# A change to a kernel

A Trainium2 kernel in Tile for eight cores. Each change is traced through the code before it is run; then its result is given, and at the end why.

## The inputs

From the reference program:

~~~python
D_MODEL = 1024
BATCH = 1
SEQ = 512
DEPTH = 2
N_A = DEPTH // 2
N_B = DEPTH - N_A
N_HEADS = 16
HEAD_DIM = D_MODEL // N_HEADS
CONV_W = 3
D_FF = 2816
Q_BLOCK = 128
EPS = 1e-6
kernel_name = "yoco_shortconv_fox_hybrid"
_drawn_inputs = setup_float32
def setup_float32(seed: int = 0) -> dict:
    key = jax.random.key(0)
    ks = jax.random.split(key, 17)
    f32 = jnp.float32
    out_scale = (2 * DEPTH) ** -0.5
    def nrm(k, shape, scale):
        return jax.random.normal(k, shape, f32) * scale
    def gain(k, shape):
        return 1.0 + 0.02 * jax.random.normal(k, shape, f32)
    x = nrm(ks[0], (BATCH, SEQ, D_MODEL), 1.0)
    attn_norm = gain(ks[1], (DEPTH, D_MODEL))
    ffn_norm = gain(ks[2], (DEPTH, D_MODEL))
    a_w_in = nrm(ks[3], (N_A, D_MODEL, 3 * D_MODEL), D_MODEL ** -0.5)
    a_conv = nrm(ks[4], (N_A, CONV_W, D_MODEL), CONV_W ** -0.5)
    a_w_out = nrm(ks[5], (N_A, D_MODEL, D_MODEL), out_scale * D_MODEL ** -0.5)
    kv_norm = gain(ks[6], (D_MODEL,))
    w_kvf = jnp.concatenate([
        nrm(ks[7], (D_MODEL, 2 * D_MODEL), D_MODEL ** -0.5),
        nrm(ks[8], (D_MODEL, N_HEADS), 0.1 * D_MODEL ** -0.5),
    ], axis=1)
    b_f = jax.random.uniform(ks[9], (N_HEADS,), f32, 1.0, 6.0)
    k_norm = gain(ks[10], (HEAD_DIM,))
    b_w_qg = nrm(ks[11], (N_B, D_MODEL, 2 * D_MODEL), D_MODEL ** -0.5)
    q_norm = gain(ks[12], (N_B, HEAD_DIM))
    b_w_out = nrm(ks[13], (N_B, D_MODEL, D_MODEL), out_scale * D_MODEL ** -0.5)
    ffn_w_up = nrm(ks[14], (DEPTH, D_MODEL, 2 * D_FF), D_MODEL ** -0.5)
    ffn_conv = nrm(ks[15], (DEPTH, CONV_W, D_FF), CONV_W ** -0.5)
    ffn_w_down = nrm(ks[16], (DEPTH, D_FF, D_MODEL), out_scale * D_FF ** -0.5)
    return {"x": x, "attn_norm": attn_norm, "ffn_norm": ffn_norm,
            "a_w_in": a_w_in, "a_conv": a_conv, "a_w_out": a_w_out,
            "kv_norm": kv_norm, "w_kvf": w_kvf, "b_f": b_f, "k_norm": k_norm,
            "b_w_qg": b_w_qg, "q_norm": q_norm, "b_w_out": b_w_out,
            "ffn_w_up": ffn_w_up, "ffn_conv": ffn_conv, "ffn_w_down": ffn_w_down}
def setup_float32(seed=0):
    import zlib
    import numpy as np
    out = dict(_drawn_inputs(seed))
    spreads = {}
    factors = {'attn_norm': 3.323,
     'ffn_norm': 5.113,
     'kv_norm': 25.968,
     'k_norm': 24.21,
     'q_norm': 29.185}
    for name, (base, spread) in spreads.items():
        noise = np.random.default_rng([zlib.crc32(name.encode()), seed]).standard_normal(out[name].shape)
        drawn = base * np.exp(spread * noise) if base else spread * noise
        out[name] = __import__('jax').numpy.asarray(drawn.astype(out[name].dtype))
    for name, factor in factors.items():
        out[name] = (out[name] * factor).astype(out[name].dtype)
    return out
def setup_inputs():
    return {k: jnp.asarray(v).astype(jnp.bfloat16) for k, v in setup_float32(0).items()}
~~~

## The kernel

This version passes the check below.

~~~python
import concourse.bass as bass
from concourse import mybir
F32 = mybir.dt.float32
F16 = mybir.dt.float16
BF16 = mybir.dt.bfloat16
ACT = mybir.ActivationFunctionType
OP = mybir.AluOpType
AX = mybir.AxisListType
P = 128
S = 512
D = 1024
K = 8
C = 2
CS = S // C
NB = S // P
BC = CS // P
DFF = 2816
HF = DFF // 8
JT = [118, 117, 117]
EPS = 1e-6
NEG = -1e30
QR = 66
ALL = ("core_a", "core_b", "hbm")
GROUPS = [list(range(8))]
ORDER = [
    32, 0, 15, 4, 21, 22, 25, 35, 27, 37, 36, 23, 29, 17, 26, 38, 1, 5, 28, 33, 30, 31, 39, 34,
    18, 2, 6, 16, 3, 7, 24, 19, 9, 20, 10, 13, 40, 11, 14, 124, 12, 8, 41, 42, 43, 44, 58, 59,
    60, 46, 61, 45, 62, 64, 262, 47, 63, 48, 50, 65, 66, 49, 67, 51, 52, 56, 54, 263, 68, 55, 264, 70,
    73, 57, 69, 72, 228, 71, 231, 53, 232, 230, 233, 229, 265, 227, 226, 74, 75, 77, 87, 78, 79, 76, 80, 81,
    86, 82, 83, 84, 96, 85, 89, 97, 90, 88, 91, 98, 92, 99, 93, 94, 95, 100, 102, 104, 101, 103, 105, 106,
    107, 108, 109, 112, 111, 110, 115, 132, 127, 118, 128, 113, 129, 146, 114, 119, 130, 133, 120, 131, 121, 125, 122, 123,
    134, 147, 126, 148, 135, 149, 136, 156, 137, 166, 138, 167, 150, 181, 139, 158, 151, 159, 168, 172, 140, 152, 160, 141,
    142, 144, 153, 143, 161, 169, 171, 145, 240, 170, 238, 235, 162, 237, 241, 239, 157, 154, 173, 155, 183, 116, 174, 117,
    221, 163, 184, 182, 175, 164, 191, 176, 165, 219, 177, 185, 212, 223, 192, 178, 186, 215, 213, 193, 187, 179, 194, 242,
    188, 222, 198, 208, 204, 195, 180, 205, 189, 243, 214, 196, 217, 190, 207, 236, 224, 197, 225, 244, 220, 216, 218, 234,
    209, 199, 201, 252, 200, 245, 247, 246, 206, 253, 248, 203, 210, 202, 249, 254, 211, 250, 251, 267, 268, 269, 271, 270,
    257, 255, 258, 272, 266, 256, 259, 295, 285, 260, 273, 275, 261, 274, 284, 278, 276, 277, 354, 293, 279, 355, 283, 280,
    357, 294, 287, 353, 296, 298, 356, 288, 308, 286, 307, 289, 281, 301, 282, 316, 297, 358, 302, 317, 299, 303, 300, 306,
    290, 373, 359, 371, 310, 304, 382, 291, 292, 305, 360, 311, 362, 312, 361, 309, 363, 370, 369, 398, 380, 364, 381, 365,
    366, 313, 383, 395, 319, 374, 314, 385, 318, 322, 396, 367, 375, 388, 368, 323, 376, 315, 384, 389, 329, 372, 386, 390,
    405, 336, 320, 387, 377, 406, 330, 394, 321, 339, 399, 379, 391, 378, 335, 393, 324, 327, 340, 400, 397, 326, 392, 328,
    401, 346, 325, 337, 407, 402, 347, 338, 409, 331, 404, 408, 403, 341, 410, 344, 332, 343, 412, 333, 345, 342, 428, 334,
    413, 418, 348, 430, 411, 419, 429, 415, 349, 420, 431, 417, 414, 433, 350, 416, 432, 351, 421, 434, 352, 439, 436, 441,
    440, 438, 435, 442, 422, 437, 450, 423, 443, 425, 444, 426, 424, 427, 447, 451, 448, 449, 446, 452, 445, 454, 456, 453,
    457, 458, 542, 459, 455, 543, 460, 462, 461, 478, 472, 463, 473, 465, 464, 474, 497, 468, 475, 469, 487, 476, 470, 471,
    499, 477, 500, 507, 489, 501, 490, 488, 508, 502, 509, 491, 503, 479, 498, 492, 480, 493, 510, 481, 522, 494, 511, 504,
    482, 523, 495, 524, 496, 505, 525, 512, 506, 483, 526, 484, 527, 544, 514, 513, 528, 485, 515, 486, 545, 529, 516, 532,
    517, 530, 518, 533, 534, 531, 519, 535, 552, 520, 553, 536, 521, 537, 554, 539, 538, 546, 555, 540, 547, 556, 541, 558,
    564, 557, 548, 559, 549, 565, 550, 560, 566, 561, 466, 562, 567, 467, 568, 551, 563, 569,
]
class Tile_:
    def __init__(self, make, shape, dt, psum=False, tag=None, bufs=0, real=None):
        self.make, self.shape, self.dt, self.psum = make, list(shape), dt, psum
        self.tag, self.bufs, self.real = tag, bufs, real
        self.ops = []
    def get(self):
        if self.real is None:
            self.real = self.make()
        return self.real
    def __getitem__(self, ix):
        return Ref(self, [], None)[ix]
class Ref:
    def __init__(self, tile, chain, box):
        self.tile, self.chain, self.box = tile, chain, box
    def __getitem__(self, ix):
        box = self.box
        if box is None:
            ixs = ix if isinstance(ix, tuple) else (ix,)
            full = all(isinstance(i, slice) and i == slice(None) for i in ixs)
            if not full:
                box = []
                for d, n in enumerate(self.tile.shape):
                    i = ixs[d] if d < len(ixs) else slice(None)
                    if isinstance(i, slice):
                        lo, hi, st = i.indices(n)
                        box.append((lo, hi, st))
                    else:
                        box.append((i, i + 1, 1))
        return Ref(self.tile, self.chain + [("__getitem__", (ix,), {})], box)
    def _add(self, name, *a, **k):
        return Ref(self.tile, self.chain + [(name, a, k)], self.box)
    def rearrange(self, *a, **k):
        return self._add("rearrange", *a, **k)
    def unsqueeze(self, *a):
        return self._add("unsqueeze", *a)
    def to_broadcast(self, *a):
        return self._add("to_broadcast", *a)
    def bitcast(self, *a):
        return self._add("bitcast", *a)
    def real(self):
        o = self.tile.get()
        for name, a, k in self.chain:
            o = getattr(o, name)(*a, **k)
        return o
    def region(self):
        return self.box or [(0, n, 1) for n in self.tile.shape]
    def parts(self):
        lo, hi, st = self.region()[0]
        return len(range(lo, hi, st))
    def cols(self):
        n = 1
        for lo, hi, st in self.region()[1:]:
            n *= len(range(lo, hi, st))
        return n
def _real(v):
    return v.real() if isinstance(v, Ref) else v
def _overlap(a, b):
    for (lo, hi, st), (lo2, hi2, st2) in zip(a, b):
        if hi <= lo2 or hi2 <= lo:
            return False
        if st == st2 and st > 1 and (lo - lo2) % st:
            return False
    return True
class Op_:
    def __init__(self, eng, fn, reads, writes, dur, lat, kind=None, dma=0.0):
        self.eng, self.fn, self.reads, self.writes = eng, fn, reads, writes
        self.dur, self.lat, self.kind, self.dma = dur, lat, kind, dma
        self.deps, self.outs, self.n, self.prio = {}, [], 0, 0.0
        self.tiles = []
        for r in reads + writes:
            if r.tile not in self.tiles:
                self.tiles.append(r.tile)
class Rec:
    def __init__(self):
        self.ops, self.hist, self.tags = [], {}, {}
    def add(self, op, after=()):
        last = self.ops[-1] if self.ops else None
        if (
            op.kind == "mm" and last is not None and last.kind == "mm"
            and (op.join or last.n_mm < 8 and last.writes[0].tile is op.writes[0].tile and not op.fresh)
        ):
            self._deps(op, last)
            fn0, fn1 = last.fn, op.fn
            last.fn = lambda: (fn0(), fn1())
            last.reads += op.reads
            last.writes += op.writes
            last.dur += op.dur
            last.n_mm += 1
            for t in op.tiles:
                if t not in last.tiles:
                    last.tiles.append(t)
                    if not t.ops and t.tag:
                        self.tags.setdefault(t.tag, []).append(t)
                    t.ops.append(last)
            return last
        self._deps(op, op)
        for a in after:
            op.deps[a] = None
        self.ops.append(op)
        for t in op.tiles:
            if not t.ops and t.tag:
                self.tags.setdefault(t.tag, []).append(t)
            t.ops.append(op)
        return op
    def _deps(self, op, into):
        for ref, wr in [(r, False) for r in op.reads] + [(r, True) for r in op.writes]:
            reg = ref.region()
            for o, box, w in self.hist.get(id(ref.tile), ()):
                if (w or wr) and o is not into and _overlap(reg, box):
                    l = o.lat if w else 0.05
                    into.deps[o] = max(into.deps.get(o, 0.0), l)
        for ref, wr in [(r, False) for r in op.reads] + [(r, True) for r in op.writes]:
            self.hist.setdefault(id(ref.tile), []).append((into, ref.region(), wr))
    def run(self):
        ops = self.ops
        assert sorted(ORDER) == list(range(len(ops)))
        at = {ops[i]: n for n, i in enumerate(ORDER)}
        for o in ops:
            assert all(at[d] < at[o] for d in o.deps)
        for i in ORDER:
            ops[i].fn()
class Eng:
    def __init__(self, rec, name, eng, is32):
        self.rec, self.name, self.eng, self.is32 = rec, name, eng, is32
    def __getattr__(self, meth):
        def call(*a, **k):
            return self._call(meth, a, k)
        return call
    def _call(self, meth, a, k):
        extra_r = k.pop("also_reads", [])
        extra_w = k.pop("also_writes", [])
        after = k.pop("after", ())
        fresh = k.pop("fresh", False)
        run = k.pop("run", 512)
        join = k.pop("join", False)
        a = list(a)
        writes, reads = [], []
        for i, v in enumerate(a):
            if isinstance(v, Ref):
                (writes if i == 0 else reads).append(v)
        for n, v in k.items():
            if isinstance(v, Ref):
                (writes if n in ("out", "accum_out") else reads).append(v)
        if meth == "tensor_tensor_reduce":
            r = a[7]
            reads.remove(r)
            writes.append(r)
        f = getattr(self.eng, meth)
        def fn():
            return f(*[_real(v) for v in a], **{n: _real(v) for n, v in k.items()})
        dur, lat, kind, dma = self._cost(meth, a, k, reads, writes, run)
        op = Op_(self.name, fn, reads + extra_r, writes + extra_w, dur, lat, kind, dma)
        op.n_mm = 1
        op.fresh = fresh
        op.join = join
        return self.rec.add(op, after)
    def _cost(self, meth, a, k, reads, writes, run):
        w = writes[0] if writes else None
        n = max([r.cols() for r in reads + writes], default=1)
        if meth == "dma_start":
            nb = 2 * w.cols() * w.parts() if w is not None else 2 * n * 128
            return 0.45, 1.7, "d", max(0.02, nb / 360e3 * (512.0 / min(run, 512)))
        if self.name == "T":
            c = w.cols() if meth == "transpose" else reads[1].cols()
            f = 4 if reads[0].tile.dt in self.is32 else 1
            return max(c, 56) * f / 1960.0, 0.25, "mm", 0.0
        if self.name == "V":
            s = 0.065 if not any(r.tile.psum for r in reads) else 0.09
            wide = any(r.tile.dt in self.is32 for r in reads + writes)
            ptr = sum(1 for v in a[2:] if isinstance(v, Ref)) * 0.03
            if meth == "memset":
                return 0.03 + n / 4000.0, 0.15, None, 0.0
            if meth in ("tensor_scalar", "tensor_copy"):
                return s + ptr + n / (960.0 * (1 if wide and any(r.tile.psum for r in reads) else 2 if wide else 2 if any(r.tile.psum for r in reads) else 3.7)), 0.16, None, 0.0
            if meth == "tensor_tensor" and not wide:
                return s + n / 1920.0, 0.16, None, 0.0
            return s + ptr + n / 960.0, 0.16, None, 0.0
        if self.name == "A":
            if meth.startswith("preload"):
                return 1.3, 0.05, "p", 0.0
            return 0.1 + n * 0.00083 + 0.09 * sum(isinstance(k.get(x), Ref) for x in ("scale", "bias")), 0.18, None, 0.0
        if self.name == "G":
            if meth == "memset":
                return 0.05 + n / 2000.0, 0.15, None, 0.0
            if meth == "tensor_tensor":
                return 0.36 + 0.16 * n if n <= 8 else 0.3 + n / 700.0, 0.2, None, 0.0
            return 0.25 + n / 400.0, 0.2, None, 0.0
        return 0.1, 0.1, None, 0.0
def input_shard_spec():
    return {
        "ffn_norm": (None, ALL),
        "a_conv": (None, None, ALL),
        "a_w_out": (None, None, ALL),
        "b_f": (ALL,),
        "b_w_out": (None, None, ALL),
        "ffn_conv": (None, None, ALL),
        "ffn_w_down": (None, None, ALL),
    }
def kernel(tc, ins, outs):
    nc = tc.nc
    with (
        tc.sbuf_pool(name="const", bufs=1) as cp,
        tc.sbuf_pool(name="work", bufs=2) as wp,
        tc.psum_pool(name="psum", bufs=1) as pp,
        nc.allow_non_contiguous_dma(reason="small per-channel vectors"),
    ):
        bufs, slots = {}, {}
        def xbuf(name, slot, shape, dt):
            if slot not in slots:
                slots[slot] = Tile_(None, shape, dt, real=cp.tile(shape, dt, name=slot, tag=slot))
            bufs[name] = slots[slot]
        for c in range(C):
            for n, slot in {"xn": "g1", "bu": "g0", "x1": "g1", "x2": "g2", "o": "g0", "x3": "g1"}.items():
                xbuf("%s_%d" % (n, c), "%s_%d" % (slot, c), [P, K, CS], F16)
            for n in ("s1", "s2", "s3"):
                xbuf("%s_%d" % (n, c), "%s_%d" % (n, c), [P, K, BC], F32)
            for l in range(2):
                for j in range(3):
                    xbuf("h%d_%d_%d" % (l, c, j), "h_%d_%d" % (c, j), [P, K, CS], F16)
        for t in range(NB):
            c, b = divmod(t, BC)
            flat = slots["g2_%d" % c].real[:].rearrange("p k s -> p (k s)")[:, b * D:(b + 1) * D]
            bufs["y_%d" % t] = Tile_(None, [P, K, P], BF16, real=flat.rearrange("p (k s) -> p k s", k=K).bitcast(BF16))
        names = list(bufs)
        with tc.collective(replica_groups=GROUPS, shared_outs=[s_.real[:] for s_ in slots.values()], sems=len(names)) as cc:
            sem = dict(zip(names, cc.sems))
            with tc.manual_schedule():
                rec = Rec()
                body(tc, nc, ins, outs, cp, wp, pp, cc, bufs, sem, rec)
                rec.run()
def body(tc, nc, ins, outs, cp, wp, pp, cc, bufs, sem, rec):
    V, A, G, T, Y = (
        Eng(rec, n, e, {F32}) for n, e in zip("VAGTY", (nc.vector, nc.scalar, nc.gpsimd, nc.tensor, nc.sync))
    )
    out = outs[0]
    tbl = Tile_(None, [1, 1], F32)
    def ct(shape, dt, name):
        return Tile_(None, shape, dt, real=cp.tile(shape, dt, name=name, tag=name))
    def wt(shape, dt, tag, bufs=2):
        return Tile_(lambda: wp.tile(shape, dt, name=tag, tag=tag, bufs=bufs), shape, dt, tag=tag, bufs=bufs)
    def pt_(shape, dt, tag, bufs):
        return Tile_(lambda: pp.tile(shape, dt, name=tag, tag=tag, bufs=bufs), shape, dt, psum=True, tag=tag, bufs=bufs)
    def mm():
        return pt_([P, 512], F32, "mm", 3)
    def mst():
        return pt_([P, 512], F32, "st", 2)
    def tp(dt=F16):
        return pt_([P, 1024 if dt != F32 else 512], dt, "tp", 2)
    sm = Tile_(None, [P, 512], F32, psum=True, real=pp.tile([P, 512], F32, name="sm", tag="sm", bufs=1))
    x = ins["x"][0]
    TS = CS // K
    pa = nc.scalar.partition_id()
    xr = ct([C * TS, D], BF16, "xr")
    xd = ()
    for c in range(C):
        xd = [A.dma_start(out=xr[c * TS:(c + 1) * TS, :], in_=x[bass.ds(pa * TS + c * CS, TS), :], after=xd)]
    g_bc = ct([C * TS, D], BF16, "g_bc")
    xd = A.dma_start(out=g_bc[:], in_=ins["attn_norm"][0:1, :].to_broadcast([C * TS, D]), after=xd)
    A.preload_act_table(ACT.Silu, also_writes=[tbl[:]], after=[xd])
    vr = ct([16, P], BF16, "vr")
    pid = nc.sync.partition_id()
    yd = ()
    wi = ct([P, K, 3 * P], BF16, "wi")
    for i in (1, 2, 0):
        yd = [Y.dma_start(
            out=wi[:, :, i * P:(i + 1) * P],
            in_=ins["a_w_in"][0, :, bass.ds(pid * P + i * D, P)].rearrange("(k p) c -> p k c", p=P),
            run=256,
            after=yd,
        )]
    yd = [Y.dma_start(out=vr[0:3, :], in_=ins["a_conv"][0], after=yd)]
    an_r = ct([8, P], BF16, "an_r")
    Y.dma_start(out=an_r[:], in_=ins["attn_norm"][1].rearrange("(k p) -> k p", p=P), after=yd)
    x_own = ct([P, NB, P], BF16, "x_own")
    w_out = ct([P, K, P], BF16, "w_out")
    Y.dma_start(out=vr[3:5, :], in_=ins["ffn_norm"][:], after=yd)
    Y.dma_start(out=vr[5:13, :], in_=ins["kv_norm"].rearrange("(k p) -> k p", p=P), after=yd)
    fc_r = ct([6, HF], BF16, "fc_r")
    Y.dma_start(out=fc_r[:], in_=ins["ffn_conv"].rearrange("l w h -> (l w) h"), after=yd)
    qk_r = ct([2, 64], BF16, "qk_r")
    w_up = [ct([P, K, 2, HF], BF16, "w_up%d" % l) for l in range(2)]
    w_dn = [ct([118, K, 3, P], BF16, "w_dn%d" % l) for l in range(2)]
    wb = ct([P, K, 514], F16, "wb")
    wb_raw = wb[:].bitcast(BF16)
    wb_out = ct([P, K, P], BF16, "wb_out")
    bf_bc = ct([P, 2], BF16, "bf_bc")
    def load_up(l, i, after=()):
        Y.dma_start(
            after=after,
            out=w_up[l][:, :, i, :],
            in_=ins["ffn_w_up"][l, :, bass.ds(pid * HF + i * DFF, HF)].rearrange("(k p) c -> p k c", p=P),
        )
    def load_dn(l):
        src = ins["ffn_w_down"][l].rearrange("(r h) c -> r (h c)", r=K)
        Y.dma_start(
            out=w_dn[l][0:117, :, :, :].rearrange("p r j c -> p r (j c)"),
            in_=src[:, 0:117 * 3 * P].rearrange("r (p f) -> p r f", f=3 * P),
        )
        Y.dma_start(after=yd if l == 0 else (), out=w_dn[l][117:118, :, 0, :], in_=src[:, 351 * P:352 * P].rearrange("r (o c) -> o r c", o=1))
    qg = ins["b_w_qg"][0]
    kv = ins["w_kvf"]
    WBP = ((0, qg, 0, P), (P, kv, 0, P), (2 * P, kv, D, P), (3 * P, qg, D, P), (4 * P, kv, 2 * D, 2))
    def load_wb(i):
        o, src, base, n = WBP[i]
        Y.dma_start(out=wb_raw[:, :, o:o + n], in_=src[:, bass.ds(pid * n + base, n)].rearrange("(k p) c -> p k c", p=P), run=2 * n)
    def load_small():
        Y.dma_start(out=qk_r[0:1, :], in_=ins["q_norm"][0:1, :], after=yd)
        Y.dma_start(out=qk_r[1:2, :], in_=ins["k_norm"][:].unsqueeze(0), after=yd)
        Y.dma_start(out=bf_bc[:], in_=ins["b_f"][:].unsqueeze(0).to_broadcast([P, 2]), after=yd)
    load_small()
    def later_up(l, i):
        return (lambda: w_up[l][0:1, 0, i, 0:1], lambda: load_up(l, i))
    def later_dn(l):
        return (lambda: w_dn[l][:, 0, 0, 0:1], lambda: load_dn(l))
    def later_wb(i, more=lambda: None):
        o = WBP[i][0]
        return (lambda: wb_raw[0:1, 0, o:o + 1], lambda: (load_wb(i), more()))
    later_wo = (
        lambda: wb_out[0:1, 0, 0:1],
        lambda: Y.dma_start(out=wb_out[:], in_=ins["b_w_out"][0].rearrange("(k p) c -> p k c", p=P), run=256),
    )
    first = (
        (lambda: w_out[0:1, 0, 0:1],
         lambda: Y.dma_start(out=w_out[:], in_=ins["a_w_out"][0].rearrange("(k p) c -> p k c", p=P), run=256)),
        (lambda: x_own[0:1, 0, 0:1],
         lambda: Y.dma_start(out=x_own[:], in_=x[:, bass.ds(pid * P, P)].rearrange("(t p) c -> p t c", p=P), run=256)),
        later_up(0, 0),
    )
    prefetch = {
        "xn_1": first, "bu_0": [later_up(0, 1)], "s1_0": [later_dn(0)],
        "s1_1": [later_wb(1, lambda: load_wb(4)), later_wb(0)], "h0_0_0": [later_wb(2), later_wb(3)],
        "q_0": [later_wo], "q_1": [later_up(1, 0)], "q_2": [later_up(1, 1)], "q_3": [later_dn(1)],
    }
    def fetch(name, op):
        for g, load in prefetch.get(name, ()):
            G.memset(g(), 0.0, after=[op])
            load()
    def gather(name, src, parts=P):
        d = bufs[name]
        def fn():
            dr = d[:].real()
            inc = cc.remote_dma_broadcast_einops(dr[0:parts], src.real(), remote_sem=sem[name], repeat="R p f -> S p R f")
            cc.wait_inc(sem[name], inc, acquire=[dr])
        wide = 2 if src.tile.dt == F32 else 1
        op = Op_("G", fn, [src], [d[:]], 0.05, 0.45, "x", max(0.02, src.parts() * src.cols() * 16 * wide / 360e3))
        fetch(name, rec.add(op))
    id32 = ct([P, P], F32, "id32")
    G.memset(id32[:], 1.0)
    G.affine_select(out=id32[:], in_=id32[:], pattern=[[-1, P]], compare_op=OP.is_equal, fill=0.0, base=0, channel_multiplier=1)
    warm = ct([P, 512], BF16, "warm")
    V.memset(warm[:], 0.0)
    mhalf = ct([P, 4], F32, "mhalf")
    V.memset(mhalf[:], -0.5)
    idb = ct([P, P], BF16, "idb")
    V.tensor_copy(idb[:], id32[:])
    id16 = ct([P, P], F16, "id16")
    V.tensor_copy(id16[:], id32[:])
    ones32 = ct([P, P], F32, "ones32")
    V.memset(ones32[:], 1.0)
    onesb = ct([P, 1], BF16, "onesb")
    V.memset(onesb[:], 1.0)
    tri = ct([P, P], F32, "tri")
    G.memset(tri[:], 1.0)
    G.affine_select(out=tri[:], in_=tri[:], pattern=[[1, P]], compare_op=OP.is_ge, fill=0.0, base=0, channel_multiplier=-1)
    mask = ct([P, P], BF16, "mask")
    G.memset(mask[:], 0.0)
    G.affine_select(out=mask[:], in_=mask[:], pattern=[[-1, P]], compare_op=OP.is_ge, fill=NEG, base=0, channel_multiplier=1)
    ch = ct([P, 2 + S], F16, "ch")
    V.memset(ch[:, 0:2], 0.0)
    a_sb = [[ct([P, 2 + S], F16, "a%d_%d" % (l, j)) for j in range(3)] for l in range(2)]
    for l in range(2):
        for j in range(3):
            V.memset(a_sb[l][j][:, 0:2], 0.0)
    nat = [ct([P, 4, QR], F16, "nat%d" % t) for t in range(NB)]
    for t in range(NB):
        V.memset(nat[t][:, 0:2, 64:66], 16.0)
    gcol = ct([QR, 1], F32, "gcol")
    V.memset(gcol[64:66, :], 1.0)
    def warm_at(op):
        w = mm()
        T.matmul(w[:], warm[:, 0:P], warm[:], start=True, stop=True, after=[op])
    def warm_pe(n):
        w = mst()
        for _ in range(n):
            T.matmul(w[:], warm[:, 0:P], warm[:], start=True, stop=True)
    warm_pe(12)
    NT = C * TS
    junk = wt([NT, D], BF16, "junk", 1)
    ss = ct([NT, 1], F32, "ss")
    A.activation(junk[:], xr[:], ACT.Square, accum_out=ss[:])
    t1x = ct([NT, 1], F32, "t1x")
    V.tensor_scalar(t1x[:], ss[:], 1.0 / D, EPS, OP.mult, OP.add)
    rx = ct([NT, 1], F32, "rx")
    rop = G.tensor_tensor(rx[:], t1x[:], mhalf[0:NT, 0:1], OP.pow)
    xgn = ct([NT, D], F16, "xgn")
    V.tensor_tensor(xgn[:], xr[:], g_bc[:], OP.mult)
    xn = ct([NT, D], F16, "xn")
    pt = tp(F16)
    for z in range(2):
        V.tensor_scalar(xn[:, z * 512:(z + 1) * 512], xgn[:, z * 512:(z + 1) * 512], rx[:], None, OP.mult)
    for k in range(K):
        T.transpose(pt[:, k * NT:(k + 1) * NT], xn[:, k * P:(k + 1) * P], id16[0:NT, 0:NT])
    for c in range(C):
        xs = ct([P, CS], F16, "xs%d" % c)
        src = pt[:, 0:K * NT].rearrange("p (k c s) -> p k c s", k=K, c=C)[:, :, c, :]
        dst = xs[:].rearrange("p (k s) -> p k s", k=K)
        (A.copy if c else V.tensor_copy)(dst, src)
        gather("xn_%d" % c, xs[:])
    for _ in range(10):
        warm_at(rop)
    def conv_(dst, src, w, lo, n, parts):
        t0 = wt([P, CS], F16, "cv0")
        A.activation(t0[0:parts, 0:n], src[0:parts, lo:lo + n], ACT.Identity, scale=w[0])
        t1 = wt([P, CS], F32, "cv1")
        V.scalar_tensor_tensor(t1[0:parts, 0:n], src[0:parts, lo + 1:lo + 1 + n], w[1], t0[0:parts, 0:n], OP.mult, OP.add)
        V.scalar_tensor_tensor(dst, src[0:parts, lo + 2:lo + 2 + n], w[2], t1[0:parts, 0:n], OP.mult, OP.add)
    def in_mm(c, i):
        p_ = mm()
        for k in range(K):
            T.matmul(
                p_[:, 0:CS].rearrange("p (r s) -> p r s", r=8), wi[:, k, i * P:(i + 1) * P],
                bufs["xn_%d" % c][:, :, k * TS:(k + 1) * TS], start=k == 0, stop=k == K - 1,
            )
        return p_
    vrf = ct([P, 13], F32, "vrf")
    anf = ct([P, 8], F32, "anf")
    fcf = ct([P, 3, 6], F32, "fcf")
    xres = ct([P, S], F32, "xres")
    resg = ct([P, S], F32, "resg")
    def vectors():
        pt = tp(BF16)
        T.transpose(pt[:, 0:13], vr[0:13, :], idb[0:13, 0:13])
        T.transpose(pt[:, 48:56], an_r[:], idb[0:8, 0:8])
        for j in range(3):
            T.transpose(pt[0:JT[j], 16 + 8 * j:22 + 8 * j], fc_r[:, j::3], idb[0:6, 0:6])
        V.tensor_copy(vrf[:], pt[:, 0:13])
        for j in range(3):
            V.tensor_copy(fcf[0:JT[j], j, :], pt[0:JT[j], 16 + 8 * j:22 + 8 * j])
        V.tensor_copy(anf[:], pt[:, 48:56])
    vectors()
    for c in range(C):
        pc = in_mm(c, 1)
        ph = in_mm(c, 2)
        pb = in_mm(c, 0)
        c_sb = wt([P, CS], F32, "c_sb")
        A.copy(c_sb[:], pc[:, 0:CS])
        V.tensor_tensor(ch[:, 2 + c * CS:2 + (c + 1) * CS], ph[:, 0:CS], c_sb[:], OP.mult)
        u = wt([P, CS], F32, "u")
        conv_(u[:], ch, [vrf[:, i:i + 1] for i in range(3)], c * CS, CS, P)
        bu = wt([P, CS], F16, "bu")
        V.tensor_tensor(bu[:], pb[:, 0:CS], u[:], OP.mult)
        gather("bu_%d" % c, bu[:])
    pt = tp(BF16)
    for t in range(NB):
        T.transpose(pt[:, t * P:(t + 1) * P], x_own[:, t, :], idb[:])
    A.copy(xres[:], pt[:, 0:S])
    A.activation(resg[:], pt[:, 0:S], ACT.Identity, scale=vrf[:, 3:4])
    def out_mm(c, w, name):
        p_ = sm[:, 256:512]
        for k in range(K):
            T.matmul(p_, w[:, k, :], bufs[name][:, k, :], start=k == 0, stop=k == K - 1, fresh=k == 0)
        return p_
    def send_x(c, p_, name, res, resg_, g, dst):
        cs = slice(c * CS, (c + 1) * CS)
        p_ = p_ if isinstance(p_, Ref) else p_[:, 0:CS]
        xg = wt([P, CS], F16, "xg")
        if g is None:
            xop = V.tensor_tensor(xg[:], p_, res[:, cs], OP.add)
        else:
            xop = V.scalar_tensor_tensor(xg[:], p_, g, resg_[:, cs], OP.mult, OP.add)
        gather(name, xg[:])
        V.tensor_tensor(dst[:, cs], p_, res[:, cs], OP.add)
        if name[:2] != "x2":
            for _ in range(3 if name == "x3_0" else 2):
                warm_at(xop)
        sq = wt([P, CS], BF16, "sq")
        A.activation(sq[:], dst[:, cs], ACT.Square)
        return sq
    nsend = []
    def send_s(sq, sname):
        o = 32 + 2 * len(nsend)
        nsend.append(sname)
        for b in range(BC):
            T.matmul(sm[:, o + b:o + b + 1], sq[:, b * P:(b + 1) * P], onesb[:], start=True, stop=True)
        sc = wt([P, BC], F32, "sc")
        V.tensor_copy(sc[:], sm[:, o:o + BC])
        gather(sname, sc[:])
    def norm_cols(sname, dt=F32):
        st = wt([P, BC], F32, "st")
        V.tensor_reduce(st[:], bufs[sname][:].rearrange("p r b -> p b r"), AX.X, OP.add)
        t1 = wt([P, BC], F32, "t1")
        V.tensor_scalar(t1[:], st[:], 1.0 / D, EPS, OP.mult, OP.add)
        r = wt([P, BC], dt, "r16" if dt == F16 else "r")
        G.tensor_tensor(r[:], t1[:], mhalf[:, 0:BC], OP.pow)
        return t1, r
    def norm_rows(sname):
        _, r = norm_cols(sname, F16)
        p_ = tp(F32)
        for b in range(BC):
            T.matmul(p_[:, b * P:(b + 1) * P], r[:, b:b + 1].to_broadcast([P, P]), id16[:], start=True, stop=True)
        rb = wt([P, CS], F32, "rb")
        A.copy(rb[:], p_[:, 0:CS])
        return rb
    def up_mm(l, c, j, i, xname, p_):
        n = JT[j]
        src = bufs["%s_%d" % (xname, c)]
        o = i * CS
        for k in range(K):
            T.matmul(p_[0:n, o:o + CS], w_up[l][:, k, i, j::3], src[:, k, :], start=k == 0, stop=k == K - 1, fresh=k == 0)
    def up_a(l, c, j, pa, rb):
        n = JT[j]
        V.tensor_tensor(a_sb[l][j][0:n, 2 + c * CS:2 + (c + 1) * CS], pa[0:n, 0:CS], rb[0:n, :], OP.mult)
        u = wt([P, CS], F32, "u")
        conv_(u[0:n, :], a_sb[l][j], [fcf[0:n, j, 3 * l + i:3 * l + i + 1] for i in range(3)], c * CS, CS, n)
        s_ = wt([P, CS], F32, "silu")
        A.activation(s_[0:n, :], u[0:n, :], ACT.Silu, also_reads=[tbl[:]])
        return s_
    def up_g(l, c, j, pg, rb, s_):
        n = JT[j]
        gr = wt([P, CS], F32, "gr")
        h = wt([P, CS], F16, "h", 4)
        if j < 2:
            G.tensor_tensor(gr[0:n, :], s_[0:n, :], rb[0:n, :], OP.mult)
            V.tensor_tensor(h[0:n, :], pg[0:n, CS:2 * CS], gr[0:n, :], OP.mult)
        else:
            V.tensor_tensor(gr[0:n, :], pg[0:n, CS:2 * CS], rb[0:n, :], OP.mult)
            V.tensor_tensor(h[0:n, :], gr[0:n, :], s_[0:n, :], OP.mult)
        gather("h%d_%d_%d" % (l, c, j), h[0:n, :], n)
    def ffn_up(l, c, xname, sname):
        rb = norm_rows("%s_%d" % (sname, c))
        for j in range(3):
            p_ = (mm, mst)[(3 * c + j) % 5 > 2]()
            up_mm(l, c, j, 0, xname, p_)
            up_mm(l, c, j, 1, xname, p_)
            s_ = up_a(l, c, j, p_, rb)
            up_g(l, c, j, p_, rb, s_)
    x1 = ct([P, S], F32, "x1f")
    x2 = ct([P, S], F32, "x2f")
    x3 = ct([P, S], F32, "x3f")
    for c in range(C):
        p_ = out_mm(c, w_out, "bu_%d" % c)
        send_s(send_x(c, p_, "x1_%d" % c, xres, resg, vrf[:, 3:4], x1), "s1_%d" % c)
    for c in range(C):
        ffn_up(0, c, "x1", "s1")
    def down_mm(c):
        p_ = mm()
        for j in range(3):
            n = JT[j]
            for k in range(K):
                T.matmul(p_[:, 0:CS], w_dn[0][0:n, k, j, :], bufs["h0_%d_%d" % (c, j)][0:n, k, :], start=j == 0 and k == 0, stop=j == 2 and k == K - 1, fresh=k == 0)
        return p_
    bff = ct([P, 2], F32, "bff")
    def fold_wb(i, eng):
        o, _, _, n = WBP[i]
        for k in range(K):
            gs = anf[:, k:k + 1] if i in (0, 3) else vrf[:, 5 + k:6 + k]
            if eng is A:
                A.activation(wb[:, k, o:o + n], wb_raw[:, k, o:o + n], ACT.Identity, scale=gs)
            else:
                eng.tensor_scalar(wb[:, k, o:o + n], wb_raw[:, k, o:o + n], gs, None, OP.mult)
    A.preload_act_table_set("natural_log_exp_and_others", also_writes=[tbl[:]])
    fold_wb(3, A)
    fold_wb(2, A)
    fold_wb(0, V)
    fold_wb(4, V)
    fold_wb(1, V)
    for c in range(C):
        p_ = down_mm(c)
        send_s(send_x(c, p_, "x2_%d" % c, x1, None, None, x2), "s2_%d" % c)
    V.tensor_copy(bff[:], bf_bc[:])
    pt = tp(BF16)
    T.transpose(pt[0:64, 0:2], qk_r[:], idb[0:2, 0:2])
    qn = wt([64, 2], F32, "qn")
    V.tensor_copy(qn[:], pt[0:64, 0:2])
    V.scalar_tensor_tensor(gcol[0:64, :], qn[:, 0:1], 0.125, qn[:, 1:2], OP.mult, OP.mult)
    A.activation(resg[:], x2[:], ACT.Identity, scale=vrf[:, 4:5])
    v_sb = ct([P, NB, P], F16, "v_sb")
    sig = ct([P, NB, P], F32, "sig")
    ls = ct([P, NB, 2], F32, "ls")
    TH = ct([QR, 4, S], F16, "TH")
    def qkv_mm(t):
        c, b = divmod(t, BC)
        src = bufs["x2_%d" % c]
        bs = slice(b * P, (b + 1) * P)
        pq = mm()
        pf = sm[:, 2 * t:2 * t + 2]
        for k in range(K):
            T.matmul(pf, src[:, k, bs], wb[:, k, 512:514], start=k == 0, stop=k == K - 1, fresh=k == 0)
        for k in range(K):
            T.matmul(pq[:], src[:, k, bs], wb[:, k, 0:512], start=k == 0, stop=k == K - 1, join=True)
        return pq, pf
    def cols_for(c):
        t1, r = norm_cols("s2_%d" % c)
        et = wt([P, BC], F32, "et")
        V.tensor_scalar(et[:], t1[:], EPS, None, OP.mult)
        nr = wt([P, BC], F32, "nr")
        V.tensor_scalar(nr[:], r[:], -1.0, None, OP.mult)
        return r, et, nr
    def qe1(t, pq, pf, cols):
        b = t % BC
        r, et, nr = (z[:, b:b + 1] for z in cols)
        f = wt([P, 2], F32, "f")
        V.scalar_tensor_tensor(f[:], pf, r, bff[:], OP.mult, OP.add)
        fa = wt([P, 2], F32, "fa")
        V.scalar_tensor_tensor(fa[:], f[:], -1.0, f[:], OP.mult, OP.min)
        sq = wt([P, 256], F32, "sqk")
        A.activation(sq[:], pq[:, 0:256], ACT.Square)
        A.activation(fa[:], fa[:], ACT.Exp, also_reads=[tbl[:]])
        A.activation(fa[:], fa[:], ACT.Ln, bias=1.0, also_reads=[tbl[:]])
        s4 = wt([P, 4], F32, "s4")
        V.tensor_reduce(s4[:], sq[:].rearrange("p (h d) -> p h d", h=4), AX.X, OP.add)
        d4 = wt([P, 4], F32, "d4")
        V.tensor_scalar(d4[:], s4[:], 1.0 / 64, et, OP.mult, OP.add)
        rq = wt([P, 4], F32, "rq")
        fetch("q_%d" % t, G.tensor_tensor(rq[:], d4[:], mhalf[:], OP.pow))
        V.scalar_tensor_tensor(ls[:, t, :], f[:], 0.0, fa[:], OP.min, OP.subtract)
        e = wt([P, P], F32, "e", 4)
        A.activation(e[:], pq[:, 384:512], ACT.Exp, scale=nr, also_reads=[tbl[:]])
        A.activation(v_sb[:, t, :], pq[:, 256:384], ACT.Identity, scale=r)
        return rq, e
    def qnat(t, pq, rq):
        V.tensor_tensor(
            nat[t][:, :, 0:64], pq[:, 0:256].rearrange("p (h d) -> p h d", h=4), rq[:].unsqueeze(2).to_broadcast([P, 4, 64]), OP.mult
        )
    def gate_sig(t, e):
        A.activation(e[:], e[:], ACT.Ln, bias=1.0, also_reads=[tbl[:]])
        A.activation(sig[:, t, :], e[:], ACT.Exp, scale=-1.0, also_reads=[tbl[:]])
    lsum = ct([P, NB, 2], F32, "lsum")
    def cum(t):
        pcu = sm[:, 16 + 2 * t:18 + 2 * t]
        before = ls[:, 0, :]
        if t > 1:
            before = lsum[:, t, :]
            V.tensor_tensor(before, ls[:, t - 1, :], ls[:, 0, :] if t == 2 else lsum[:, t - 1, :], OP.add)
        T.matmul(pcu, tri[:], ls[:, t, :], start=True, stop=t == 0, fresh=True)
        if t:
            T.matmul(pcu, ones32[:], before, start=False, stop=True)
        V.tensor_scalar(nat[t][:, 2:4, 64], pcu, -1.0 / 16, None, OP.mult)
        V.scalar_tensor_tensor(nat[t][:, 2:4, 65], pcu, -1.0 / 16, nat[t][:, 2:4, 64], OP.mult, OP.subtract)
    def qk_tr(t):
        pt = tp(F16)
        for i in range(4):
            T.transpose(pt[0:QR, i * P:(i + 1) * P], nat[t][:, i, :], id16[:])
        V.tensor_copy(TH[:, 0:2, t * P:(t + 1) * P], pt[0:QR, 0:256].rearrange("p (i s) -> p i s", i=2))
        A.activation(TH[:, 2:4, t * P:(t + 1) * P], pt[0:QR, 256:512].rearrange("p (i s) -> p i s", i=2), ACT.Identity, scale=gcol[:, 0:1])
    oT = [ct([P, CS], F16, "oT%d" % c) for c in range(C)]
    def s_mm(i, h):
        W = (i + 1) * P
        ps = mst()
        T.matmul(ps[:, 0:W], TH[:, h, i * P:(i + 1) * P], TH[:, 2 + h, 0:W], start=True, stop=False)
        T.matmul(ps[:, W - P:W], idb[:], mask[:], start=False, stop=True)
        return ps
    def s_exp(i, h, ps, l_):
        W = (i + 1) * P
        nm = wt([P, 1], F32, "nm", 4)
        V.tensor_reduce(nm[:], ps[:, 0:W], AX.X, OP.max, negate=True)
        pr = wt([P, S], F16, "pr", 4)
        op = A.activation(pr[:, 0:W], ps[:, 0:W], ACT.Exp, bias=nm[:], accum_out=l_[:, h:h + 1], also_reads=[tbl[:]])
        if i > 1:
            warm_at(op)
        return pr
    def p_tr(i, h, pr):
        W = (i + 1) * P
        pt = tp(F16)
        for kb in range(i + 1):
            T.transpose(pt[:, kb * P:(kb + 1) * P], pr[:, kb * P:(kb + 1) * P], id16[:])
        pts = wt([P, S], F16, "pts", 4)
        if h:
            V.tensor_copy(pts[:, 0:W], pt[:, 0:W])
        else:
            A.copy(pts[:, 0:W], pt[:, 0:W])
        return pts
    def attn_s(i):
        l_ = wt([P, 2], F32, "l_", 4)
        ps = [s_mm(i, h) for h in range(2)]
        return [s_exp(i, h, ps[h], l_) for h in range(2)], l_
    def attn_pv(i, st):
        prs, l_ = st
        rl = wt([P, 2], F32, "rl", 4)
        V.reciprocal(rl[:], l_[:])
        sl = wt([P, P], F32, "sl", 4)
        for h in range(2):
            hs = slice(h * 64, (h + 1) * 64)
            G.tensor_scalar(sl[:, hs], sig[:, i, hs], rl[:, h:h + 1], None, OP.mult)
        po = sm[:, 64 + 192 * (i % 2):192 + 192 * (i % 2)]
        pts = [p_tr(i, h, prs[h]) for h in range(2)]
        for h in range(2):
            for kb in range(i + 1):
                T.matmul(po[:, h * 64:(h + 1) * 64], pts[h][:, kb * P:(kb + 1) * P], v_sb[:, kb, h * 64:(h + 1) * 64], start=kb == 0, stop=kb == i)
        og = wt([P, P], F16, "og")
        op = V.tensor_tensor(og[:], po, sl[:], OP.mult)
        if i > 1:
            warm_at(op)
            warm_at(op)
        return og
    def o_tr(i, og):
        c, b = divmod(i, BC)
        pt = tp(F16)
        T.transpose(pt[:, 0:P], og[:], id16[:])
        V.tensor_copy(oT[c][:, b * P:(b + 1) * P], pt[:, 0:P])
    for c in range(C):
        for t in (2 * c, 2 * c + 1):
            pq, pf = qkv_mm(t)
            if t % BC == 0:
                cols = cols_for(c)
            rq, e = qe1(t, pq, pf, cols)
            qnat(t, pq, rq)
            cum(t)
            qk_tr(t)
            gate_sig(t, e)
        for i in (2 * c, 2 * c + 1):
            o_tr(i, attn_pv(i, attn_s(i)))
        gather("o_%d" % c, oT[c][:])
    A.preload_act_table(ACT.Silu, also_writes=[tbl[:]])
    for c in range(C):
        p_ = out_mm(c, wb_out, "o_%d" % c)
        send_s(send_x(c, p_, "x3_%d" % c, x2, resg, vrf[:, 4:5], x3), "s3_%d" % c)
    for c in range(C):
        ffn_up(1, c, "x3", "s3")
    x3T = ct([P, NB, P], F32, "x3T")
    for c in range(C):
        pt = tp(F32)
        for b in range(BC):
            T.matmul(pt[:, b * P:(b + 1) * P], x3[:, c * CS + b * P:c * CS + (b + 1) * P], id32[:], start=True, stop=True)
        A.copy(x3T[:, c * BC:(c + 1) * BC, :], pt[:, 0:CS].rearrange("p (b s) -> p b s", b=BC))
    for t in range(NB):
        c, b = divmod(t, BC)
        bs = slice(b * P, (b + 1) * P)
        p_ = mm()
        for j in range(3):
            n = JT[j]
            for k in range(K):
                T.matmul(p_[:, 0:P], bufs["h1_%d_%d" % (c, j)][0:n, k, bs], w_dn[1][0:n, k, j, :], start=j == 0 and k == 0, stop=j == 2 and k == K - 1, fresh=k == 0)
        y = wt([P, P], BF16, "y", 4)
        V.tensor_tensor(y[:], p_[:, 0:P], x3T[:, t, :], OP.add)
        gather("y_%d" % t, y[:])
        Y.dma_start(out=out[0, t * P:(t + 1) * P, :].rearrange("p (r c) -> p r c", r=K), in_=bufs["y_%d" % t][:])
~~~

## The check

Each version is built for the chip and then run in the instruction-level simulator with its race detector on. The run must end, and the outputs must be finite and agree with the reference within bounds. A version can fail by a data race, a semaphore race, a deadlock, NaN or inf, wrong values, a read of memory that it has not written, or a refusal by the build. The simulator fills memory that was never written with NaN and refuses most reads of bytes that still belong to an earlier tile. Tile gives a tile its slot at its first write; tiles of one tag take their slots in the order in which the code first writes them, while other ready work may be reordered; a deadlock over slots is found when the kernel is built. The race detector takes semaphore waits and drains, with what follows from them, as order. Queue order serves between TensorE's matmuls and transposes, except in the row-tile case below; on another engine it does not order a compute instruction's write after an earlier compute instruction's read, whatever the distance. It also counts as data races, when nothing orders them, two engines on one PSUM bank and 32-partition quadrant, reads included; two matmuls from different row tiles of one tiling mode into one bank and quadrant; and two Pool instructions in which different Q7 cores both read or both write the same 16 partitions, the cores being counted from each operand's start partition. A wait on an engine's compute instruction covers its earlier compute instructions. Most reads of SBUF or PSUM bytes last written under another tensor's name are refused, padding included.

## Change 1, to the kernel above

~~~diff
--- before.py
+++ after.py
@@ -23,30 +23,31 @@
 ALL = ("core_a", "core_b", "hbm")
 GROUPS = [list(range(8))]
 ORDER = [
-    32, 0, 15, 4, 21, 22, 25, 35, 27, 37, 36, 23, 29, 17, 26, 38, 1, 5, 28, 33, 30, 31, 39, 34,
-    18, 2, 6, 16, 3, 7, 24, 19, 9, 20, 10, 13, 40, 11, 14, 124, 12, 8, 41, 42, 43, 44, 58, 59,
-    60, 46, 61, 45, 62, 64, 262, 47, 63, 48, 50, 65, 66, 49, 67, 51, 52, 56, 54, 263, 68, 55, 264, 70,
-    73, 57, 69, 72, 228, 71, 231, 53, 232, 230, 233, 229, 265, 227, 226, 74, 75, 77, 87, 78, 79, 76, 80, 81,
-    86, 82, 83, 84, 96, 85, 89, 97, 90, 88, 91, 98, 92, 99, 93, 94, 95, 100, 102, 104, 101, 103, 105, 106,
-    107, 108, 109, 112, 111, 110, 115, 132, 127, 118, 128, 113, 129, 146, 114, 119, 130, 133, 120, 131, 121, 125, 122, 123,
-    134, 147, 126, 148, 135, 149, 136, 156, 137, 166, 138, 167, 150, 181, 139, 158, 151, 159, 168, 172, 140, 152, 160, 141,
-    142, 144, 153, 143, 161, 169, 171, 145, 240, 170, 238, 235, 162, 237, 241, 239, 157, 154, 173, 155, 183, 116, 174, 117,
-    221, 163, 184, 182, 175, 164, 191, 176, 165, 219, 177, 185, 212, 223, 192, 178, 186, 215, 213, 193, 187, 179, 194, 242,
-    188, 222, 198, 208, 204, 195, 180, 205, 189, 243, 214, 196, 217, 190, 207, 236, 224, 197, 225, 244, 220, 216, 218, 234,
-    209, 199, 201, 252, 200, 245, 247, 246, 206, 253, 248, 203, 210, 202, 249, 254, 211, 250, 251, 267, 268, 269, 271, 270,
-    257, 255, 258, 272, 266, 256, 259, 295, 285, 260, 273, 275, 261, 274, 284, 278, 276, 277, 354, 293, 279, 355, 283, 280,
-    357, 294, 287, 353, 296, 298, 356, 288, 308, 286, 307, 289, 281, 301, 282, 316, 297, 358, 302, 317, 299, 303, 300, 306,
-    290, 373, 359, 371, 310, 304, 382, 291, 292, 305, 360, 311, 362, 312, 361, 309, 363, 370, 369, 398, 380, 364, 381, 365,
-    366, 313, 383, 395, 319, 374, 314, 385, 318, 322, 396, 367, 375, 388, 368, 323, 376, 315, 384, 389, 329, 372, 386, 390,
-    405, 336, 320, 387, 377, 406, 330, 394, 321, 339, 399, 379, 391, 378, 335, 393, 324, 327, 340, 400, 397, 326, 392, 328,
-    401, 346, 325, 337, 407, 402, 347, 338, 409, 331, 404, 408, 403, 341, 410, 344, 332, 343, 412, 333, 345, 342, 428, 334,
-    413, 418, 348, 430, 411, 419, 429, 415, 349, 420, 431, 417, 414, 433, 350, 416, 432, 351, 421, 434, 352, 439, 436, 441,
-    440, 438, 435, 442, 422, 437, 450, 423, 443, 425, 444, 426, 424, 427, 447, 451, 448, 449, 446, 452, 445, 454, 456, 453,
-    457, 458, 542, 459, 455, 543, 460, 462, 461, 478, 472, 463, 473, 465, 464, 474, 497, 468, 475, 469, 487, 476, 470, 471,
-    499, 477, 500, 507, 489, 501, 490, 488, 508, 502, 509, 491, 503, 479, 498, 492, 480, 493, 510, 481, 522, 494, 511, 504,
-    482, 523, 495, 524, 496, 505, 525, 512, 506, 483, 526, 484, 527, 544, 514, 513, 528, 485, 515, 486, 545, 529, 516, 532,
-    517, 530, 518, 533, 534, 531, 519, 535, 552, 520, 553, 536, 521, 537, 554, 539, 538, 546, 555, 540, 547, 556, 541, 558,
-    564, 557, 548, 559, 549, 565, 550, 560, 566, 561, 466, 562, 567, 467, 568, 551, 563, 569,
+    33, 2, 15, 0, 29, 34, 38, 25, 31, 30, 17, 16, 35, 36, 32, 22, 3, 1, 21, 39, 18, 37, 28, 27,
+    23, 4, 5, 26, 20, 19, 6, 24, 7, 9, 12, 142, 13, 8, 41, 40, 10, 42, 43, 14, 45, 44, 11, 73,
+    46, 72, 69, 47, 74, 48, 71, 49, 56, 75, 52, 55, 59, 62, 65, 67, 63, 54, 66, 57, 51, 64, 70, 68,
+    58, 50, 61, 60, 273, 76, 274, 85, 80, 81, 77, 78, 82, 83, 244, 86, 84, 79, 88, 275, 276, 87, 89, 91,
+    90, 113, 100, 92, 114, 97, 98, 115, 99, 101, 103, 102, 104, 106, 105, 116, 107, 112, 94, 117, 95, 96, 119, 108,
+    118, 109, 123, 110, 120, 124, 53, 125, 93, 126, 111, 127, 128, 121, 130, 129, 145, 146, 174, 147, 133, 131, 136, 148,
+    132, 137, 150, 149, 138, 139, 140, 176, 143, 144, 151, 177, 141, 152, 178, 153, 175, 179, 154, 180, 184, 134, 185, 181,
+    189, 186, 155, 182, 156, 187, 164, 183, 157, 188, 191, 199, 158, 192, 166, 159, 162, 160, 193, 163, 167, 165, 201, 161,
+    246, 202, 245, 194, 135, 190, 168, 195, 250, 169, 196, 203, 200, 170, 237, 247, 171, 251, 204, 209, 238, 205, 172, 197,
+    173, 210, 241, 220, 206, 243, 211, 221, 227, 242, 198, 239, 253, 212, 252, 249, 224, 207, 235, 213, 208, 234, 254, 232,
+    214, 228, 216, 215, 236, 233, 248, 255, 217, 229, 240, 219, 218, 263, 256, 258, 231, 257, 223, 264, 259, 230, 222, 260,
+    225, 265, 261, 226, 262, 278, 266, 279, 268, 267, 280, 277, 282, 281, 269, 283, 306, 284, 296, 285, 295, 286, 287, 304,
+    289, 288, 305, 290, 294, 291, 298, 270, 364, 307, 319, 299, 308, 318, 300, 292, 271, 310, 297, 293, 327, 272, 311, 328,
+    317, 309, 384, 365, 366, 368, 367, 312, 301, 313, 372, 321, 314, 393, 302, 303, 375, 382, 322, 376, 369, 370, 377, 323,
+    381, 320, 391, 371, 373, 392, 315, 378, 374, 383, 316, 324, 396, 330, 380, 379, 394, 329, 325, 385, 326, 333, 122, 409,
+    407, 386, 395, 334, 387, 399, 388, 397, 406, 331, 340, 346, 400, 398, 389, 332, 401, 405, 348, 390, 347, 335, 410, 416,
+    341, 338, 350, 349, 402, 336, 411, 403, 408, 351, 419, 337, 355, 412, 404, 339, 418, 423, 356, 342, 357, 417, 352, 413,
+    424, 358, 354, 420, 359, 353, 415, 431, 414, 425, 421, 360, 439, 432, 422, 426, 441, 361, 429, 427, 440, 430, 428, 362,
+    444, 442, 343, 443, 445, 344, 450, 345, 433, 447, 451, 452, 363, 449, 434, 446, 461, 453, 448, 437, 435, 438, 454, 436,
+    455, 456, 458, 457, 459, 462, 460, 463, 465, 468, 464, 466, 467, 469, 553, 470, 473, 554, 471, 472, 488, 483, 484, 476,
+    485, 474, 498, 479, 475, 486, 508, 487, 500, 480, 509, 501, 510, 481, 490, 511, 482, 499, 502, 503, 491, 518, 523, 504,
+    492, 512, 505, 519, 513, 489, 520, 506, 514, 493, 507, 521, 515, 524, 494, 522, 516, 495, 525, 533, 517, 526, 496, 497,
+    527, 544, 535, 528, 536, 534, 529, 537, 530, 550, 543, 538, 531, 539, 557, 532, 540, 545, 558, 546, 541, 559, 547, 542,
+    563, 548, 560, 575, 549, 561, 569, 551, 555, 552, 564, 556, 570, 562, 565, 576, 566, 571, 567, 577, 572, 477, 573, 578,
+    478, 579, 568, 574, 580,
 ]
 class Tile_:
     def __init__(self, make, shape, dt, psum=False, tag=None, bufs=0, real=None):
@@ -299,17 +300,16 @@
     sm = Tile_(None, [P, 512], F32, psum=True, real=pp.tile([P, 512], F32, name="sm", tag="sm", bufs=1))
     x = ins["x"][0]
     TS = CS // K
-    pa = nc.scalar.partition_id()
+    pid = nc.sync.partition_id()
     xr = ct([C * TS, D], BF16, "xr")
-    xd = ()
-    for c in range(C):
-        xd = [A.dma_start(out=xr[c * TS:(c + 1) * TS, :], in_=x[bass.ds(pa * TS + c * CS, TS), :], after=xd)]
+    yd = ()
+    for c in range(C):
+        yd = [Y.dma_start(out=xr[c * TS:(c + 1) * TS, :], in_=x[bass.ds(pid * TS + c * CS, TS), :], after=yd)]
     g_bc = ct([C * TS, D], BF16, "g_bc")
-    xd = A.dma_start(out=g_bc[:], in_=ins["attn_norm"][0:1, :].to_broadcast([C * TS, D]), after=xd)
+    xd = A.dma_start(out=g_bc[:], in_=ins["attn_norm"][0:1, :].to_broadcast([C * TS, D]))
+    vr = ct([16, P], BF16, "vr")
+    xd = A.dma_start(out=vr[0:3, :], in_=ins["a_conv"][0], after=[xd])
     A.preload_act_table(ACT.Silu, also_writes=[tbl[:]], after=[xd])
-    vr = ct([16, P], BF16, "vr")
-    pid = nc.sync.partition_id()
-    yd = ()
     wi = ct([P, K, 3 * P], BF16, "wi")
     for i in (1, 2, 0):
         yd = [Y.dma_start(
@@ -318,7 +318,6 @@
             run=256,
             after=yd,
         )]
-    yd = [Y.dma_start(out=vr[0:3, :], in_=ins["a_conv"][0], after=yd)]
     an_r = ct([8, P], BF16, "an_r")
     Y.dma_start(out=an_r[:], in_=ins["attn_norm"][1].rearrange("(k p) -> k p", p=P), after=yd)
     x_own = ct([P, NB, P], BF16, "x_own")
@@ -433,13 +432,16 @@
         w = mst()
         for _ in range(n):
             T.matmul(w[:], warm[:, 0:P], warm[:], start=True, stop=True)
-    warm_pe(12)
+    warm_pe(8)
     NT = C * TS
-    junk = wt([NT, D], BF16, "junk", 1)
-    ss = ct([NT, 1], F32, "ss")
-    A.activation(junk[:], xr[:], ACT.Square, accum_out=ss[:])
+    H = 640
+    junk = ct([NT, D], F32, "junk")
+    ss = ct([NT, 3], F32, "ss")
+    A.activation(junk[:, 0:H], xr[:, 0:H], ACT.Square, accum_out=ss[:, 0:1])
+    V.scalar_tensor_tensor(junk[:, H:D], xr[:, H:D], 1.0 / D, xr[:, H:D], OP.mult, OP.mult, accum_out=ss[:, 1:2])
+    V.tensor_scalar(ss[:, 2:3], ss[:, 1:2], EPS, None, OP.add)
     t1x = ct([NT, 1], F32, "t1x")
-    V.tensor_scalar(t1x[:], ss[:], 1.0 / D, EPS, OP.mult, OP.add)
+    V.scalar_tensor_tensor(t1x[:], ss[:, 0:1], 1.0 / D, ss[:, 2:3], OP.mult, OP.add)
     rx = ct([NT, 1], F32, "rx")
     rop = G.tensor_tensor(rx[:], t1x[:], mhalf[0:NT, 0:1], OP.pow)
     xgn = ct([NT, D], F16, "xgn")
@@ -454,9 +456,11 @@
         xs = ct([P, CS], F16, "xs%d" % c)
         src = pt[:, 0:K * NT].rearrange("p (k c s) -> p k c s", k=K, c=C)[:, :, c, :]
         dst = xs[:].rearrange("p (k s) -> p k s", k=K)
-        (A.copy if c else V.tensor_copy)(dst, src)
+        xop = (A.copy if c else V.tensor_copy)(dst, src)
+        for _ in range(5):
+            warm_at(xop)
         gather("xn_%d" % c, xs[:])
-    for _ in range(10):
+    for _ in range(7):
         warm_at(rop)
     def conv_(dst, src, w, lo, n, parts):
         t0 = wt([P, CS], F16, "cv0")
@@ -488,6 +492,9 @@
             V.tensor_copy(fcf[0:JT[j], j, :], pt[0:JT[j], 16 + 8 * j:22 + 8 * j])
         V.tensor_copy(anf[:], pt[:, 48:56])
     vectors()
+    dg = ct([P, 3, P], BF16, "dg")
+    for i in range(3):
+        V.tensor_scalar(dg[:, i, :], idb[:], vrf[:, i:i + 1], None, OP.mult)
     for c in range(C):
         pc = in_mm(c, 1)
         ph = in_mm(c, 2)
@@ -495,10 +502,15 @@
         c_sb = wt([P, CS], F32, "c_sb")
         A.copy(c_sb[:], pc[:, 0:CS])
         V.tensor_tensor(ch[:, 2 + c * CS:2 + (c + 1) * CS], ph[:, 0:CS], c_sb[:], OP.mult)
-        u = wt([P, CS], F32, "u")
-        conv_(u[:], ch, [vrf[:, i:i + 1] for i in range(3)], c * CS, CS, P)
+        b_sb = wt([P, CS], F32, "b_sb")
+        A.copy(b_sb[:], pb[:, 0:CS])
+        pu = mst()
+        for i in range(3):
+            T.matmul(pu[:, 0:CS], dg[:, i, :], ch[:, i + c * CS:i + c * CS + CS], start=i == 0, stop=i == 2, fresh=i == 0)
         bu = wt([P, CS], F16, "bu")
-        V.tensor_tensor(bu[:], pb[:, 0:CS], u[:], OP.mult)
+        xop = V.tensor_tensor(bu[:], pu[:, 0:CS], b_sb[:], OP.mult)
+        for _ in range(4):
+            warm_at(xop)
         gather("bu_%d" % c, bu[:])
     pt = tp(BF16)
     for t in range(NB):
@@ -521,7 +533,7 @@
         gather(name, xg[:])
         V.tensor_tensor(dst[:, cs], p_, res[:, cs], OP.add)
         if name[:2] != "x2":
-            for _ in range(3 if name == "x3_0" else 2):
+            for _ in range(3 if name in ("x3_0", "x1_0") else 2):
                 warm_at(xop)
         sq = wt([P, CS], BF16, "sq")
         A.activation(sq[:], dst[:, cs], ACT.Square)
@@ -602,6 +614,11 @@
     bff = ct([P, 2], F32, "bff")
     def fold_wb(i, eng):
         o, _, _, n = WBP[i]
+        if n == 2:
+            eng.tensor_tensor(
+                wb[:, :, o:o + n], wb_raw[:, :, o:o + n], vrf[:, 5:13].unsqueeze(2).to_broadcast([P, K, n]), OP.mult
+            )
+            return
         for k in range(K):
             gs = anf[:, k:k + 1] if i in (0, 3) else vrf[:, 5 + k:6 + k]
             if eng is A:
~~~

### Trace

1. Hunks in diff order.
 - `ORDER`: a new emission list, 0 to 580 instead of 0 to 569.
 - Loads: `xr` moves to the Y queue with `pid`; `g_bc` and `vr[0:3]` go on the A queue; `pa` goes.
 - `warm_pe(12)` becomes 8. The square sum splits at `H = 640`; `junk` becomes a const F32 tile and `ss` has three columns.
 - Warm matmuls (tag `mm`) follow `xs` and `bu`; `warm_at(rop)` goes from 10 to 7.
 - `dg` [P,3,P] BF16 is new. The first conv becomes three matmuls into `pu` (tag `st`), and `b_sb` is a new work tag.
 - `x1_0` gets 3 warms. `fold_wb` for n == 2 becomes one `tensor_tensor`.

2. Does `assert sorted(ORDER) == list(range(len(ops)))` still hold? Old count 570. `warm_pe`: 12 matmuls merged as 8+4 were two ops, 8 are one: −1. Square: A+V becomes A+V+V+V: +2. Warms on `xs`: +10; on `rop`: −3. `dg`: +3. Conv: 3 ops twice removed, −6; `b_sb` and one merged `pu` op twice, +4. Warms on `bu`: +8. `x1_0`: +1. `fold_wb(4, V)`: 8 to 1, −7. The sum is +11, giving 581, which matches the highest index 580.

3. Numbering for tracing: 0,1 `xr`; 2 `g_bc`; 3 `vr[0:3]`; 4 preload; 5–7 `wi`; 39 `warm_pe`; 40–43 statistics; 44 `rop`; 48 transposes; 49 and 56 `xs`; 50–54 and 57–61 warms; 55 and 62 gathers; 69–75 `rop` warms; 76 vector transposes; 77–81 copies; 82–84 `dg`; 85–87 `pc`, `ph`, `pb`; 88 `c_sb`; 89 `ch`; 90 `b_sb`; 91 `pu`; 92 `bu`; 93–96 warms; 97 gather; 100–112 the same for c=1; 116 first `out_mm`. Index 142, listed very early, is `load_wb(4)`: it has no guard memset and no earlier writer of its columns, so the early place is legal.

4. Could the new order deadlock over `mm` slots (3)? Real tiles around the change are emitted as 85, 86, 87, 100, 101, 102, then warms 94, 95, 96. Tile 100 takes the slot of 85, whose reader 88 is listed earlier ("79, 88, 275, 276, 87, 89, 91, 90, 113, 100"). Tile 101 needs 89 and 102 needs 90; both precede. Tile 94 needs 103, 95 needs 104, 96 needs 105: "103, 102, 104, 106, 105, 116, 107, 112, 94". Warm tiles have a single access, so 53 and 122, emitted late, hold nothing. No cycle here.

5. `st` slots (2): 39, 91, 106. Tile 106 takes the slot of 39, which has no reader. Readers 92 and 107 come shortly after 91 and 106. `tp` slots (2): 48, 76, 274, 113. Tile 274 follows 49 and 56; 113 follows 77, 78, 79, 80 and, from "87, 89, 91, 90, 113", must also follow 81: it stands in "85, 80, 81, 77". Closed. The rest of the list was not walked tile by tile; `rec.run` asserts the recorded dependencies there, not the slots.

6. Is the diagonal conv the same function? `dg[:, i, :]` is `idb` scaled per partition by `vrf[:, i:i+1]`, so it is diag(w_i); `a_conv` came as BF16, so its value is exact. `ch[:, i + c * CS:i + c * CS + CS]` reads columns 0–255, 1–256, 2–257 for c=0 and 256–511 to 258–513 for c=1; the width is 514. `conv_` used `lo`, `lo+1`, `lo+2` with w0, w1, w2: identical taps. Columns 0:2 are zeroed by op 27, and chunk 1's two leading columns come from op 89. Products accumulate in FP32, the output is 256 columns in one bank, `start` on i=0 only. BF16 stationary with F16 moving already stands in `out_mm` (`w_out` with `bu`).

7. `V.tensor_tensor(bu[:], pu[:, 0:CS], b_sb[:], OP.mult)` has one PSUM input; the Trainium skill's PSUM page allows at most one per VectorE instruction. `b_sb` is written by `A.copy` from `pb` before. A reads the `pb` bank while T writes the `pu` bank: separate tiles, separate banks.

8. Remote reuse: `x1_c` lands in g1, where `xn_c` was. Can a peer still be reading `xn_c`? A core sends `x1_c` after all `bu_c` arrived, and `bu_c` needs `pu` (so `ph` and `pc`) and `b_sb` (so `pb`). All three readers of `xn_c` on the sender of `bu_c` are finished, so the removed vector conv took no necessary wait with it.

9. Statistics: column 0 is the sum of squares over 0:640; column 1 is the sum of x·(1/D)·x over 640:1024; column 2 adds EPS; `t1x = ss0/D + ss2`. That equals the old mean plus EPS. Writers of columns 0 and 1 are on A and V, disjoint bytes; the reads of 42 and 43 follow 41, 40, 42 in "41, 40, 10, 42, 43". The same-engine read of an accumulator needs a semaphore, which the framework emits since `accum_out` is an operand. `junk` halves are disjoint and F32. Whether `scalar_tensor_tensor` sums its accumulator as `activation` does, rather than folding by `op1`, is not on a printed line; the Trainium skill does not say. This is the one open spot.

10. Loads: `xr` rows `pid * 32 + c * 256`, 32 each, as before; `pid` is defined before use and belongs to the sync engine that issues. `vr` rows 0:3 come from A, 3:13 from Y; op 76 follows 3, 9, 10. `vrf` precedes `dg`: 77 before 82, 83, 84.

11. `fold_wb(4)`: output `wb[:, :, 512:514]` F16 over the same bytes as the BF16 input, same element order, so each element is read before it is overwritten at its own place. `vrf[:, 5:13]` with `unsqueeze(2).to_broadcast([P, 8, 2])` gives gain 5+k for block k, as the loop did. The FP32 operand rules out the packed mode, and two-source operations have no split-half mode. Legal.

12. Space: growth is `junk` +2048 B, `dg` 768 B, `b_sb` 2×1024 B. A sum of the printed tiles gives about 189,000 B per partition against roughly 212,000. PSUM stays 3+2+2+1 = 8 banks.

13. Weighing: the count, slots, taps, remote reuse and space all close. The riskiest new access is `pu` sharing the `st` slots, closed by the placement of 92 and 107 soon after 91 and 106. The residual risk is the vector accumulator's operation (values or build). The forecast is a pass.

Verdict before the run: it passes the check (chance of passing: 84 in 100).

### Result

The version passed the check.

## Why change 1 passed

A near version read memory that it had not written, or went out of bounds:

~~~text
concourse.bass_interp.WorkerFailure: Worker process crashed during simulation: 1 (exit code 1), 2 (exit code 1), 3 (exit code 1), 4 (exit code 1), 5 (exit code 1), 6 (exit code 1), 7 (exit code 1), 8 (exit code 1)
Worker 1 raised ValueError: xr_129: access pattern [[32768, 2], [1, 32768]] at element offset 0, with 2-byte elements, spans bytes [0, 65536) of each partition, counted from the tensor's first byte there, but the tensor's bytes there are [0, 2048). On trn2 a run past the end does not wrap into the next partition: it lands on whatever is allocated after the tensor in the same one. Keep the access inside the tensor, or allocate one tensor that covers the whole range
[cut]
~~~

From that version to this one (the hunks that bear on the fault; one other is left out):

~~~diff
--- before.py
+++ after.py
@@ -303,8 +303,7 @@
     pid = nc.sync.partition_id()
     xr = ct([C * TS, D], BF16, "xr")
-    yd = [Y.dma_start(
-        out=xr[:].rearrange("(c s) d -> c s d", c=C),
-        in_=x.rearrange("(c r s) d -> r c s d", c=C, r=K)[bass.ds(pid, 1)].rearrange("o c s d -> (o c) s d"),
-    )]
+    yd = ()
+    for c in range(C):
+        yd = [Y.dma_start(out=xr[c * TS:(c + 1) * TS, :], in_=x[bass.ds(pid * TS + c * CS, TS), :], after=yd)]
     g_bc = ct([C * TS, D], BF16, "g_bc")
     xd = A.dma_start(out=g_bc[:], in_=ins["attn_norm"][0:1, :].to_broadcast([C * TS, D]))
~~~

The place that could most easily break is the load of `xr`, moved by this change to the sync queue. Each core needs two runs of 32 rows (`TS = CS // K`), one per half of the sequence, stacked on 64 partitions.

The near version did this in one DMA with `out=xr[:].rearrange("(c s) d -> c s d", c=C)`. That splits the partition axis, so the leading dim becomes c with step 32 rows × 1024 = 32768 elements, and s, d merge into a run of 32768. The message shows exactly this: `[[32768, 2], [1, 32768]]`, spanning 65536 bytes per partition where `xr` holds 2048.

The deciding rule is on the skill pages, and the message states its second half: an SBUF operand takes its partitions from dim 0 only; later dims run on inside the partition, past the tensor's end.

The passing version loops `for c in range(C)` and writes `xr[c * TS:(c + 1) * TS, :]`, a plain partition slice of 32 rows with 1024 elements each, so dim 0 steps one row and every partition gets its own 2048 bytes. With two ops instead of one, `ORDER` must also hold one index more; it ends at 580 here, and the near version's list is not printed.

On a chip. No chip run of this version is shown, and a pass in the simulator leaves that open.

The trace in hindsight. Step 10 comes nearest: it recounts the rows, "`pid * 32 + c * 256`, 32 each", but never says that the destination stays a partition slice, which is what the near version lost. Step 13 names `pu` as the riskiest access; the run that passed shows no fault there.

Step 12's "`junk` +2048 B" recounts. The old `junk` was BF16 with one slot, 2048 B, and the new is F32, 4096 B; that difference is 2048, so the growth figure stands, and only its total, "about 189,000 B", is unshown work.



The count of 581 in step 2 recounts. Step 5 left the rest of the list unwalked; step 9 left the accumulator's operation open. The pass settles both for the simulator and build only.

To carry over. When a load's destination in SBUF is regrouped or moved, check that partitions are stepped by dim 0 alone; blocks of partitions need separate DMAs or blocking on the DRAM side.
